# A change to a kernel

A Trainium2 kernel in raw Bass. Each change is traced through the code before it is run; then its result is given, and at the end why.

## The inputs

From the reference program:

~~~python
D_MODEL = 1024
BATCH = 1
SEQ = 1024
DEPTH = 2
DEC_BATCH = 1
DEC_SEQ = 256
PAST_LEN = 128
N_MIXERS = 2
N_ATTN_LAYERS = (DEPTH + 1) // 2
N_SSM_LAYERS = DEPTH // 2
GROUP_PATTERNS = ((128, 1), (512, 4), (2048, 16))
N_ATT_GROUPS = len(GROUP_PATTERNS)
HEADS_PER_GROUP = 16
HEAD_DIM = 64
ATT_WIDTH = HEADS_PER_GROUP * HEAD_DIM
ATT_IN_COLS = N_ATT_GROUPS * 3 * ATT_WIDTH + ATT_WIDTH
ROPE_THETA = 10000.0
SSM_WIDTH = D_MODEL
SSM_GROUP = 16
SSM_GROUPS = SSM_WIDTH // SSM_GROUP
SSM_STATE = 64
SSM_CHUNK = 128
DT_MIN = 0.001
DT_MAX = 0.1
NORM_EPS = 1e-6
kernel_name = "hybrid_dilated_attn_s5_encoder"
~~~

The reference program's inputs, by name, type and shape:

~~~text
x_prompt: float32 [1, 1024, 1024]
x_sample: float32 [1, 256, 1024]
attn_norm: float32 [1, 1024]
attn_w_in: float32 [1, 1024, 10240]
attn_w_out: float32 [1, 1024, 1024]
ssm_norm: float32 [1, 1024]
ssm_w_in: float32 [1, 1024, 2048]
ssm_a_re: float32 [1, 2, 64, 64]
ssm_a_im: float32 [1, 2, 64, 64]
ssm_log_step: float32 [1, 2, 64]
ssm_b_re: float32 [1, 2, 64, 64, 16]
ssm_b_im: float32 [1, 2, 64, 64, 16]
ssm_c_re: float32 [1, 2, 64, 16, 64]
ssm_c_im: float32 [1, 2, 64, 16, 64]
ssm_d: float32 [1, 1024]
ssm_w_glu: float32 [1, 1024, 1024]
ssm_b_glu: float32 [1, 1024]
ssm_w_out: float32 [1, 1024, 1024]
final_norm: float32 [1024]
~~~

## The kernel

This version passes the check below. Parts that the changes do not touch are left out, as marked.

~~~python
import math
from contextlib import ExitStack, contextmanager
import concourse.bass as bass
from concourse import mybir
F32 = mybir.dt.float32
F32R = mybir.dt.float32r
ALU = mybir.AluOpType
ACT = mybir.ActivationFunctionType
AX = mybir.AxisListType
P = 128
D = 1024
KT = D // P
PROMPT, SAMPLE = 1024, 256
TOK = PROMPT + SAMPLE
TILES = TOK // P
PT = PROMPT // P
GROUPS = 3
HEADS = 16
# ... lines 19 to 25 left out
CHUNKS = ((0, 512), (512, 512), (1024, 256))
BIG = 1e30
SG, SC, SS = 64, 16, 64
L = 8
NC = TOK // L
PC, SCH = PROMPT // L, SAMPLE // L
GB = 8
NB = SG // GB
SCOLS = NC + 2
TWO_PI = 6.283185307179586
POWER_TASKS = 2 * NB
# ... lines 37 to 60 left out
    first = len(value_blocks(g)) - 2
# ... lines 62 to 70 left out
    return own + [(PROMPT, P), (PROMPT + P, P)]
# ... lines 72 to 77 stand in the diff
        return self.ctx.enter_context(self.nc.sbuf_tensor(f"{self.stage}_{name}", shape, dt))
# ... lines 79 to 93 stand in the diff
    pe.matmul(out, lh, rl, start=False, stop=False)
    return pe.matmul(out, ll, rh, start=False, stop=last)
# ... lines 96 to 107 left out
    hi, lo = hT
# ... lines 109 to 113 left out
        g = m.sb("gain", [P, D])
        ident = m.sb("ident", [P, P])
# ... lines 116 to 120 left out
        const_in = m.sem("const_in")
        x_in = [m.sem(f"x_in{b}") for b in range(2)]
        squared, rooted, inverted = m.sem("squared"), m.sem("rooted"), m.sem("inverted")
        normed, turned, hi_out, lo_out = m.sem("normed"), m.sem("turned"), m.sem("hi_out"), m.sem("lo_out")
        block = ctx.enter_context(m.block())
        @block.sync
        def _(sp):
            sp.dma_start(g[:], gain).then_inc(const_in, 16)
            sp.dma_start(ident[:], ident_d).then_inc(const_in, 16)
            for i in range(TILES):
                if i >= 2:
                    sp.wait_ge(normed, i - 1)
                sp.dma_start(xt[:, i % 2], x[i * P:(i + 1) * P, :]).then_inc(x_in[i % 2], 16)
# ... lines 134 to 177 left out
        def _(pe):
            pe.wait_ge(const_in, 32)
            for i in range(TILES):
                pe.wait_ge(normed, i + 1)
                for h in range(2):
                    if i >= 2:
                        pe.wait_ge(lo_out, 2 * (i - 2) + h + 1)
                    for k in range(4):
                        last = pe.transpose(banks[:, 2 * (i % 2) + h, k * P:(k + 1) * P],
                                            hn[:, i % 2, (4 * h + k) * P:(4 * h + k + 1) * P], ident[:])
                    last.then_inc(turned, 1)
# ... lines 189 to 193 left out
K_TILE, Q_TILE, V_TILE = range(3)
def chunk_slot(c):
    return (CHUNK_MMS * (c + 1) - 1) // PER_SLOT
def attend_stage(nc, w_att, tables, masks_d, ident_d, hT, o_scratch, st_scratch, ab_d, seeds, placed_d):
    with ExitStack() as ctx:
        m = Mem(nc, ctx, "att")
        raw = m.sb("raw", [P, 2, KT, P])
        wh = m.sb("wh", [P, 3, KT, P], F32R)
        wl = m.sb("wl", [P, 3, KT, P], F32R)
        rope = m.sb("rope", [P, 2, TOK])
        mask = m.sb("mask", [P, MASK_COLS])
        ident = m.sb("ident", [P, P])
# ... lines 206 to 218 left out
        st = m.sb("stats", [P, TILES, HEADS, 2])
        pj = m.ps("pj", [P, 3, 512])
# ... lines 221 to 223 left out
        const_in = m.sem("const_in")
        raw_in = [m.sem(f"raw_in{b}") for b in range(2)]
        w_hi, w_lo = m.sem("w_hi"), m.sem("w_lo")
# ... lines 227 to 229 left out
        scored, masked, expd, turned, turn_out, summed, o_out = (
            m.sem(n) for n in ("scored", "masked", "expd", "turned", "turn_out", "summed", "o_out"))
# ... lines 232 to 234 left out
        block = ctx.enter_context(m.block())
# ... lines 236 to 246 left out
        def _(sp):
            def raw_load(n):
                if n >= 2:
                    sp.wait_ge(w_hi, n - 1)
                    sp.wait_ge(w_lo, n - 1)
                sp.dma_start(raw[:, n % 2], w_att[n // 3, n % 3]).then_inc(raw_in[n % 2], 16)
# ... lines 253 to 275 left out
            def load_seed(task):
                kind, b = divmod(task, NB)
                if task >= 1:
                    sp.wait_ge(pool_step, POWER_END[task - 1])
                    kind1, b1 = divmod(task - 1, NB)
                    sp.dma_start(placed_d[kind1][b1], place[:].rearrange("p r g t c -> p r g (t c)"))\
                      .then_inc(place_stored, 16)
                if task < POWER_TASKS:
                    sp.dma_start(seed[:], seeds[kind][:, :, b * GB:(b + 1) * GB]).then_inc(seed_in, 16)
# ... lines 285 to 298 left out
            for att, proj in steps():
                if proj is not None and proj + 1 < UNITS:
# ... lines 301 to 314 stand in the diff
            sp.wait_ge(place_stored, 16 * POWER_TASKS)
            sp.wait_ge(o_stored, 16 * 3 * UNITS)
            sp.wait_ge(st_stored, 16 * 3 * GROUPS)
# ... lines 318 to 577 left out
def combine_stage(nc, w_z, ident_d, hT, o_scratch, st_scratch, y_scratch, placed_f, f_scratch):
    W = 512
    NH = W // HD
# ... lines 581 to 587 stand in the diff
        ft = m.sb("ft", [P, 4, 2, P])
        wh = m.sb("wh", [P, 2, KT, W], F32R)
        wl = m.sb("wl", [P, 2, KT, W], F32R)
        st = m.sb("stats", [P, TILES, GROUPS, HEADS, 2])
# ... lines 592 to 596 left out
        ident = m.sb("ident", [P, P])
# ... lines 598 to 601 left out
        zb = m.ps("z", [P, 2, 512])
# ... lines 603 to 609 stand in the diff
        w_hi, w_lo, z_done, gated, turned, yt_out, shares, exps, mul, mul2, y_done = (
            m.sem(n) for n in ("w_hi", "w_lo", "z_done", "gated", "turned", "yt_out", "shares", "exps", "mul",
                               "mul2", "y_done"))
        block = ctx.enter_context(m.block())
        def heads(half):
# ... lines 615 to 624 stand in the diff
                    sp.wait_ge(y_done, n - 1)
                for g in range(GROUPS):
                    sp.dma_start(o[:, n % 2, g], o_scratch[g][i * P:(i + 1) * P, W * half:W * half + W])\
                      .then_inc(o_in[n % 2], 16)
            for k in range(2 * KT):
# ... lines 630 to 637 stand in the diff
                if n - 2 < FT:
# ... lines 639 to 651 left out
            for b in range(2):
# ... lines 653 to 662 stand in the diff
                if n < STEPS:
                    act.wait_ge(z_done, n + 1)
# ... lines 665 to 670 stand in the diff
                        act.wait_ge(yt_stored[(n - 1) % 2], 16 * ((n - 1) // 2))
                    act.copy(yt[:, (n - 1) % 2], tb[:, (n - 1) % 2]).then_inc(yt_out, 1)
                if 1 <= n <= FT:
# ... lines 674 to 676 left out
                    for h in range(2):
                        act.copy(ft[:, 2 * h:2 * h + 2], fb[:, h].rearrange("p (g r n) -> p g r n", g=2, r=2))\
# ... lines 679 to 688 stand in the diff
            dve.tensor_tensor(total[:], top[:], st[:, :, 2, :, 0], ALU.min).then_inc(shares, 1)
# ... lines 690 to 707 left out
            for n in range(STEPS):
# ... lines 709 to 718 left out
                dve.tensor_tensor(o[:, n % 2, 0], o[:, n % 2, 0], o[:, n % 2, 2], ALU.add).then_inc(mul, 1)
                dve.wait_ge(mul, 4 * n + 4)
                dve.wait_ge(gated, n + 1)
# ... lines 722 to 727 stand in the diff
            for n in range(STEPS):
                half, i = divmod(n, TILES)
                pool.wait_ge(o_in[n % 2], 48 * (n // 2 + 1))
                v = o[:, n % 2, 2].rearrange("p (h d) -> p h d", d=HD)
                w = share[:, 2, i, heads(half)].unsqueeze(2).to_broadcast([P, NH, HD])
# ... lines 733 to 739 stand in the diff
                    if n >= 2:
                        pe.wait_ge(gated, n - 1)
                    for k in range(KT):
                        if i == 0:
                            pe.wait_ge(w_lo, KT * half + k + 1)
                        tok = slice(i * P, (i + 1) * P)
                        last = split_products(pe, zb[:, n % 2], (hT[0][:, k, tok], hT[1][:, k, tok]),
# ... lines 747 to 752 stand in the diff
# ... lines 753 to 756 left out
                if 1 <= n <= FT:
# ... lines 758 to 760 left out
# ... lines 761 to 773 stand in the diff
        xr = m.sb("x", [P, 2, D])
        s = m.sb("sum", [P, 2, D])
        hn = m.sb("hn", [P, 2, D])
        junk = m.sb("junk", [P, D])
        g = m.sb("gain", [P, D])
        eps = m.sb("eps", [P, 1])
        ss, rms = (m.sb(n, [P, TILES]) for n in ("sumsq", "rms"))
# ... lines 781 to 790 stand in the diff
# ... lines 791 to 793 left out
# ... lines 794 to 802 stand in the diff
                    sp.wait_ge(added, i - 1)
# ... lines 804 to 815 stand in the diff
                if res_out is not None:
                    sp.wait_ge(added, i + 1)
                    sp.dma_start(res_out[i * P:(i + 1) * P, :], s[:, i % 2]).then_inc(s_stored[i % 2], 16)
# ... lines 819 to 829 left out
        def _(act):
            def tile_hi(i):
                act.wait_ge(y_in[i % 2], 16 * (i // 2 + 1))
                if i >= 2:
# ... lines 834 to 842 stand in the diff
                if i >= 1:
                    act.wait_ge(squared, i)
                act.activation(junk[:], s[:, i % 2], ACT.Square, accum_out=ss[:, i:i + 1]).then_inc(squared, 1)
# ... lines 846 to 858 left out
        def _(dve):
            def tile_lo(i):
                dve.wait_ge(y_hi, i + 1)
# ... lines 862 to 870 stand in the diff
                dve.wait_ge(summed, i + 1)
                dve.wait_ge(x_in[i % 2], 16 * (i // 2 + 1))
# ... lines 873 to 883 left out
                if i >= 2:
                    if turning:
                        dve.wait_ge(turned, 2 * (i - 1))
                    else:
# ... lines 888 to 905 stand in the diff
                                                  (wh[:, k, cols], wl[:, k, cols]), k == 0, k == KT - 1)
# ... lines 907 to 912 stand in the diff
# ... lines 913 to 934 left out
        const_in = m.sem("const_in")
        v, finished, stored = m.sem("vector_steps"), m.sem("finished"), m.sem("stored")
# ... lines 937 to 949 left out
            def _(sp):
                for dst, src in ((are[:], "a_re"), (aim[:], "a_im"), (ls[:], "log_step"), (br[:], "b_re"), (bi[:], "b_im"),
                                 (cc[:, 0], "c_re"), (cc[:, 1], "c_im")):
                    sp.dma_start(dst, a[src]).then_inc(const_in, 16)
                sp.wait_ge(finished, 1)
                sp.dma_start(ab_scratch, small[:, 11:13]).then_inc(stored, 16)
                sp.dma_start(bb_scratch, bb[:]).then_inc(stored, 16)
                sp.dma_start(c0_scratch, cc[:]).then_inc(stored, 16)
                sp.dma_start(decay_scratch, dec[:]).then_inc(stored, 16)
                sp.wait_ge(stored, 64)
# ... lines 960 to 1038 left out
                dve.tensor_copy(dec[:, :, 1, 1], im).then_inc(finished, 1)
# ... lines 1040 to 1046 stand in the diff
    with ExitStack() as ctx:
        m = Mem(nc, ctx, "front")
        hh = m.sb("hh", [P, KT, TOK], F32R)
        hl = m.sb("hl", [P, KT, TOK], F32R)
        raw = m.sb("raw", [P, 2, KT, P])
        wh = m.sb("wh", [P, 2, KT, P], F32R)
        wl = m.sb("wl", [P, 2, KT, P], F32R)
        ot = m.sb("ot", [P, TOK])
        ub = m.sb("ub", [P, GB * NC])
        fm = m.sb("f", [P, 2, QG * 2 * P])
# ... lines 1057 to 1062 stand in the diff
        kk = fm[0:SC, 1, 0:QG * TAPS * SC].rearrange("p (g n) -> p g n", g=QG)
        bk, ck = (ub[:, j * 2 * QG * SC:(j + 1) * 2 * QG * SC].rearrange("p (r g c) -> p r g c", r=2, g=QG)
                  for j in range(2))
        sk = ub[0:SC, 4 * QG * SC:5 * QG * SC].rearrange("p (g c) -> p g c", g=QG)
# ... lines 1067 to 1072 stand in the diff
                                                                         "dec_in", "step"))
        k_in, k_done, k_out, k_skip, k_stored = (m.sem(n) for n in ("k_in", "k_done", "k_out", "k_skip", "k_stored"))
        block = ctx.enter_context(m.block())
# ... lines 1076 to 1093 stand in the diff
                    sp.wait_ge(k_skip, q)
                b, h = divmod(q, 2)
                g = slice(QG * q, QG * q + QG)
                sp.dma_start(ek, e_scratch[b, :, :, QG * h:QG * h + QG]).then_inc(k_in, 16)
# ... lines 1098 to 1157 stand in the diff
                        act.copy(dst, src.rearrange("p (n s) -> p n s", s=L)).then_inc(out, 1)
                    else:
                        act.activation(ot[:, lo:lo + cnt], src, ACT.Silu).then_inc(out, 1)
                    q = kernels_after(n, c)
# ... lines 1162 to 1168 stand in the diff
                                 [:, :, 0:(L - 1) * SC]).then_inc(k_out, 1)
                if 1 <= n <= NB:
                    for g in range(GB * (n - 1), GB * n):
                        act.wait_ge(left, g + 1)
                        src = part(g, slice(0, 64))
                        act.copy(st[0:64, g, :, 1:1 + PC], src[:, :, 0:PC]).then_inc(fwd, 1)
                        act.copy(st[0:64, g, :, PC + 2:SCOLS], src[:, :, PC:NC]).then_inc(fwd, 1)
        @block.gpsimd
# ... lines 1177 to 1184 stand in the diff
                    w_split(n + 1)
                for c in range(len(CHUNKS)):
                    q = kernels_after(n, c)
                    if q is not None:
                        pool.wait_ge(k_out, 2 * (q + 1))
                        tap0 = kk[:, :, (L - 1) * SC:L * SC]
                        pool.tensor_tensor(tap0, tap0, sk, ALU.add).then_inc(k_skip, 1)
        @block.vector
        def _(dve):
# ... lines 1194 to 1200 stand in the diff
                dve.tensor_copy(st[64:128, g, :, 1:1 + PC], src[:, :, 0:PC][:, :, ::-1]).then_inc(bwd, 1)
                dve.tensor_copy(st[64:128, g, :, PC + 2:SCOLS], src[:, :, PC:NC][:, :, ::-1]).then_inc(bwd, 1)
# ... lines 1203 to 1220 left out
                dve.tensor_tensor(cur, cur, b, ALU.add).then_inc(step, 1)
# ... lines 1222 to 1228 stand in the diff
                        pe.wait_ge(f_in[j // QG], 16 * (b + 1))
# ... lines 1230 to 1256 left out
            for n in range(NT):
                pe.wait_ge(w_lo, n + 1)
                for c, (lo, cnt) in enumerate(CHUNKS):
# ... lines 1260 to 1267 left out
                    last.then_inc(done, 1)
                    if kernels_after(n, c) is not None:
# ... lines 1270 to 1276 stand in the diff
        mm = m.sb("m", [P, 2, GB, P])
        e = m.sb("e", [P, 2, 2, GB, L * SC])
        en = m.sb("entering", [P, 2, 4, 2, NC])
        yb = m.sb("y", [P, 2, GB, NC])
        py = m.ps("y_ps", [P, 4, 512])
        w_in = [m.sem(f"w_in{b}") for b in range(2)]
        stored = [m.sem(f"stored{b}") for b in range(2)]
        fwd, bwd, done, out = (m.sem(n) for n in ("fwd", "bwd", "done", "out"))
        with m.block() as block:
            @block.sync
            def _(sp):
# ... lines 1288 to 1300 stand in the diff
                for b in range(NB):
                    if b + 2 < NB:
# ... lines 1303 to 1310 left out
            def _(pool):
                for q in range(SG // 4):
                    if q >= 2:
                        pool.wait_ge(done, 4 * (q - 1))
                    g = slice(4 * q, 4 * q + 4)
                    pool.tensor_copy(en[0:64, q % 2, :, :, 0:PC], st[0:64, g, :, 0:PC]).then_inc(fwd, 1)
                    pool.tensor_copy(en[0:64, q % 2, :, :, PC:NC], st[0:64, g, :, PC + 1:SCOLS - 1]).then_inc(fwd, 1)
            @block.vector
            def _(dve):
                for q in range(SG // 4):
                    if q >= 2:
                        dve.wait_ge(done, 4 * (q - 1))
                    g = slice(4 * q, 4 * q + 4)
                    dve.tensor_copy(en[64:128, q % 2, :, :, 0:PC], st[64:128, g, :, 0:PC][:, :, :, ::-1])\
                       .then_inc(bwd, 1)
                    dve.tensor_copy(en[64:128, q % 2, :, :, PC:NC], st[64:128, g, :, PC + 1:SCOLS - 1][:, :, :, ::-1])\
                       .then_inc(bwd, 1)
            @block.scalar
            def _(act):
                for g in range(SG):
                    b = g // GB
# ... lines 1332 to 1344 stand in the diff
                    pe.matmul(o, mm[:, b % 2, j], u[:, b % 2, j], start=True, stop=False)
                    if g % 4 == 0:
                        pe.wait_ge(fwd, 2 * (g // 4 + 1))
                        pe.wait_ge(bwd, 2 * (g // 4 + 1))
                    for ri in range(2):
# ... lines 1350 to 1356 stand in the diff
        gl = m.sb("gl", [P, KT, TOK], F32R)
# ... lines 1358 to 1363 stand in the diff
        sg = m.sb("sg", [P, TOK])
# ... lines 1365 to 1384 stand in the diff
                sp.wait_ge(mul, 3 * (n + 1))
                sp.dma_start(dest[:, :, n].rearrange("i p t -> p i t"), sg[:].rearrange("p (i t) -> p i t", t=P))\
                  .then_inc(stored, 16)
                if n + 1 < KT:
                    sp.dma_start(z[:], z_scratch[n + 1]).then_inc(z_in, 16)
            sp.wait_ge(stored, 16 * KT)
        @block.scalar
        def _(act):
            act.wait_ge(raw_in, 16)
# ... lines 1394 to 1407 stand in the diff
                        act.wait_ge(stored, 16 * n)
# ... lines 1409 to 1414 left out
        def _(dve):
            dve.wait_ge(w_hi, 1)
# ... lines 1417 to 1423 stand in the diff
                    dve.tensor_tensor(wl[:], raw[:], f(wh[:]), ALU.subtract).then_inc(w_lo, 1)
                dve.wait_ge(z_in, 16 * (n + 1))
                if n == 0:
                    dve.wait_ge(lo_, KT)
                else:
                    dve.wait_ge(mul, 3 * n)
                dve.tensor_tensor(ge[:], f(gh[:, n]), f(gl[:, n]), ALU.add).then_inc(mul, 1)
                dve.wait_ge(sig, 3 * (n + 1))
                dve.wait_ge(mul, 3 * n + 1)
# ... lines 1433 to 1453 stand in the diff
        o_scratch = [dram(f"o_scratch{g}", [TOK, D]) for g in range(GROUPS)]
        st_scratch = [dram(f"st_scratch{g}", [TOK, 2 * HEADS]) for g in range(GROUPS)]
        y_scratch = dram("y_scratch", [TILES, P, KT, P])
        x1_scratch = dram("x1_scratch", [TOK, D])
# ... lines 1458 to 1461 left out
        decay_scratch = dram("decay_scratch", [P, SG, 2, 2])
# ... lines 1463 to 1470 stand in the diff
        parameter_stage(nc, a, ab_scratch, bb_scratch, c0_scratch, decay_scratch)
        with ExitStack() as held:
            hT = tuple(held.enter_context(nc.sbuf_tensor(n, [P, KT, TOK], F32R)) for n in ("hT_hi", "hT_lo"))
# ... lines 1474 to 1477 left out
        out_stage(nc, "mix", y_scratch, a["w_out"], a["x"], a["ssm_norm"], x1_scratch, h2_scratch, a["ident"])
# ... lines 1479 to 1488 stand in the diff
    def per_state(v):
# ... lines 1490 to 1493 left out
    w_in = x["attn_w_in"][0]
# ... lines 1495 to 1508 left out
        "w_glu": tiles(x["ssm_w_glu"][0], P),
        "w_out2": tiles(x["ssm_w_out"][0], D)[0],
# ... lines 1511 to 1536 left out
~~~

## The check

Each version is built for the chip and then run in the instruction-level simulator with its race detector on. The run must end, and the outputs must be finite and agree with the reference within bounds. A version can fail by a data race, a semaphore race, a deadlock, NaN or inf, wrong values, a read of memory that it has not written, or a refusal by the build. The simulator fills memory that was never written with NaN and refuses most reads of bytes that still belong to an earlier tile.

## Change 1, to the kernel above

~~~diff
--- before.py
+++ after.py
@@ -72,6 +72,7 @@
 def f(ap):
     return ap.bitcast(F32)
 class Mem:
+    zeroed = []
     def __init__(self, nc, ctx, stage):
         self.nc, self.ctx, self.stage, self.sems = nc, ctx, stage, []
     def sb(self, name, shape, dt=F32):
@@ -79,15 +80,21 @@
     def ps(self, name, shape):
         return self.ctx.enter_context(self.nc.psum_tensor(f"{self.stage}_{name}", shape, F32))
     def sem(self, name):
-        self.sems.append(self.ctx.enter_context(self.nc.semaphore(f"{self.stage}_{name}")))
+        self.sems.append(self.nc.alloc_semaphore(f"{self.stage}_{name}"))
         return self.sems[-1]
     @contextmanager
     def block(self):
-        with self.nc.Block() as block:
+        with self.nc.Block(no_gpsimd_drain=True) as block:
             yield block
-        for sem in self.sems:
-            self.nc.gpsimd.sem_clear(sem)
-        self.nc.all_engine_barrier()
+        for sem in Mem.zeroed:
+            self.nc.release_semaphore(sem)
+        numbers = sorted(sem.num for sem in self.sems)
+        first = numbers[0]
+        for a, b in zip(numbers, numbers[1:] + [None]):
+            if b != a + 1:
+                self.nc.gpsimd.sem_clear(range(first, a + 1))
+                first = b
+        Mem.zeroed = self.sems
 def split_products(pe, out, lhs, rhs, first, last):
     (lh, ll), (rh, rl) = lhs, rhs
     pe.matmul(out, lh, rh, start=first, stop=False)
@@ -301,14 +308,14 @@
                     raw_load(3 * (proj + 1) + K_TILE)
                 if proj is None:
                     break
-                if proj <= POWER_TASKS:
-                    load_seed(proj)
                 if proj + 1 < UNITS:
                     raw_load(3 * (proj + 1) + Q_TILE)
                 swap(proj, K_TILE)
                 if proj + 1 < UNITS:
                     raw_load(3 * (proj + 1) + V_TILE)
                 swap(proj, Q_TILE)
+                if proj <= POWER_TASKS:
+                    load_seed(proj)
                 if att is not None:
                     store(att)
             store(UNITS - 1)
@@ -581,7 +588,7 @@
     STEPS = 2 * TILES
     with ExitStack() as ctx:
         m = Mem(nc, ctx, "comb")
-        RAW = 4
+        RAW = 8
         FT = 2 * NB
         raw = m.sb("raw", [P, RAW, W])
         fpre = m.sb("fpre", [P, 2, 4, P])
@@ -603,7 +610,7 @@
         tb = m.ps("turn", [P, 2, 512])
         fb = m.ps("f_turn", [P, 2, 512])
         const_in = m.sem("const_in")
-        raw_in = [m.sem(f"raw_in{b}") for b in range(4)]
+        raw_in = [m.sem(f"raw_in{b}") for b in range(RAW)]
         fpre_in, f_turned, f_out, f_stored = (m.sem(n) for n in ("fpre_in", "f_turned", "f_out", "f_stored"))
         o_in = [m.sem(f"o_in{b}") for b in range(2)]
         yt_stored = [m.sem(f"yt_stored{b}") for b in range(2)]
@@ -615,10 +622,6 @@
             return slice(NH * half, NH * half + NH)
         @block.sync
         def _(sp):
-            sp.dma_start(ident[:], ident_d).then_inc(const_in, 16)
-            for g in range(GROUPS):
-                sp.dma_start(st[:, :, g].rearrange("p i h s -> p i (h s)"),
-                             st_scratch[g].rearrange("(i p) c -> p i c", p=P)).then_inc(const_in, 16)
             def o_load(n):
                 half, i = divmod(n, TILES)
                 if n >= 2:
@@ -630,8 +633,13 @@
                 if k >= RAW:
                     sp.wait_ge(w_lo, k - RAW + 1)
                 sp.dma_start(raw[:, k % RAW], w_z[k // KT, :, k % KT]).then_inc(raw_in[k % RAW], 16)
-                if k < 2:
-                    o_load(k)
+                if k == KT - 1:
+                    sp.dma_start(ident[:], ident_d).then_inc(const_in, 16)
+                    for g in range(GROUPS):
+                        sp.dma_start(st[:, :, g].rearrange("p i h s -> p i (h s)"),
+                                     st_scratch[g].rearrange("(i p) c -> p i c", p=P)).then_inc(const_in, 16)
+                    o_load(0)
+                    o_load(1)
             for n in range(2, STEPS + 2):
                 if n < STEPS:
                     o_load(n)
@@ -653,10 +661,11 @@
                 sp.wait_ge(yt_stored[b], 16 * STEPS // 2)
         @block.scalar
         def _(act):
-            act.wait_ge(const_in, 64)
-            for k in range(2 * KT):
+            def w_split(k):
                 act.wait_ge(raw_in[k % RAW], 16 * (k // RAW + 1))
                 act.copy(wh[:, k // KT, k % KT], raw[:, k % RAW]).then_inc(w_hi, 1)
+            for k in range(KT):
+                w_split(k)
             act.wait_ge(shares, 3 + GROUPS)
             act.activation(part[:], share[:], ACT.Exp).then_inc(exps, 1)
             for n in range(STEPS + 1):
@@ -665,6 +674,8 @@
                     if n >= 2:
                         act.wait_ge(y_done, n - 1)
                     act.activation(gate[:, n % 2], zb[:, n % 2], ACT.Silu).then_inc(gated, 1)
+                if n < KT:
+                    w_split(KT + n)
                 if n >= 1:
                     act.wait_ge(turned, n)
                     if n >= 3:
@@ -679,10 +690,12 @@
                            .then_inc(f_out, 1)
         @block.vector
         def _(dve):
-            for k in range(2 * KT):
+            def w_split(k):
                 dve.wait_ge(w_hi, k + 1)
                 dve.tensor_tensor(wl[:, k // KT, k % KT], raw[:, k % RAW], f(wh[:, k // KT, k % KT]), ALU.subtract)\
                    .then_inc(w_lo, 1)
+            for k in range(KT):
+                w_split(k)
             dve.wait_ge(const_in, 64)
             dve.tensor_tensor(top[:], st[:, :, 0, :, 0], st[:, :, 1, :, 0], ALU.min).then_inc(shares, 1)
             dve.wait_ge(shares, 1)
@@ -722,6 +735,8 @@
                 if n >= 2:
                     dve.wait_ge(turned, n - 1)
                 dve.tensor_tensor(y[:, n % 2], o[:, n % 2, 0], gate[:, n % 2], ALU.mult).then_inc(y_done, 1)
+                if n < KT:
+                    w_split(KT + n)
         @block.gpsimd
         def _(pool):
             pool.wait_ge(shares, 6 + 3 * GROUPS)
@@ -733,7 +748,6 @@
                 pool.tensor_tensor(v, v, w, ALU.mult).then_inc(mul2, 1)
         @block.tensor
         def _(pe):
-            pe.wait_ge(const_in, 64)
             for n in range(STEPS + 1):
                 if n < STEPS:
                     half, i = divmod(n, TILES)
@@ -747,6 +761,8 @@
                                               (wh[:, half, k], wl[:, half, k]), k == 0, k == KT - 1)
                     last.then_inc(z_done, 1)
                 if n >= 1:
+                    if n == 1:
+                        pe.wait_ge(const_in, 64)
                     pe.wait_ge(y_done, n)
                     if n >= 3:
                         pe.wait_ge(yt_out, n - 2)
@@ -761,13 +777,18 @@
                     for j in range(8):
                         last = pe.transpose(fb[:, j // 4, (j % 4) * P:(j % 4 + 1) * P], fpre[:, j % 2, j // 2], ident[:])
                     last.then_inc(f_turned, 1)
-def out_stage(nc, name, src, w_d, res, gain, res_out, dest, ident_d):
+def out_stage(nc, name, src, w_d, res, gain, res_out, dest, ident_d, split_w=None):
     with ExitStack() as ctx:
         m = Mem(nc, ctx, name)
         turning = ident_d is not None
-        raw = m.sb("raw", [P, 2, D])
-        wh = m.sb("wh", [P, KT, D], F32R)
-        wl = m.sb("wl", [P, KT, D], F32R)
+        if split_w is None:
+            raw = m.sb("raw", [P, KT, D])
+            wh = m.sb("wh", [P, KT, D], F32R)
+            wl = m.sb("wl", [P, KT, D], F32R)
+            raw_in = [m.sem(f"raw_in{k}") for k in range(KT)]
+            w_hi, w_lo = m.sem("w_hi"), [m.sem(f"w_lo{b}") for b in range(2)]
+        else:
+            wh, wl = split_w
         yt = m.sb("yt", [P, 2, KT, P])
         yh = m.sb("yh", [P, 2, KT, P], F32R)
         yl = m.sb("yl", [P, 2, KT, P], F32R)
@@ -781,10 +802,10 @@
         rinv = m.sb("rinv", [P, 6, TILES])
         ob = m.ps("out", [P, 2, 2, 512])
         const_in = m.sem("const_in")
-        raw_in, y_in, x_in, s_stored, d_stored = ([m.sem(f"{n}{b}") for b in range(2)] for n in
-                                                 ("raw_in", "y_in", "x_in", "s_stored", "d_stored"))
-        w_hi, w_lo, y_hi, y_lo, summed, added, squared, rooted, inverted, normed = (
-            m.sem(n) for n in ("w_hi", "w_lo", "y_hi", "y_lo", "summed", "added", "squared", "rooted", "inverted",
+        y_in, x_in, s_stored, d_stored = ([m.sem(f"{n}{b}") for b in range(2)] for n in
+                                                 ("y_in", "x_in", "s_stored", "d_stored"))
+        y_hi, y_lo, summed, added, squared, rooted, inverted, normed = (
+            m.sem(n) for n in ("y_hi", "y_lo", "summed", "added", "squared", "rooted", "inverted",
                                "normed"))
         if turning:
             ident = m.sb("ident", [P, P])
@@ -794,9 +815,6 @@
         block = ctx.enter_context(m.block())
         @block.sync
         def _(sp):
-            sp.dma_start(g[:], gain).then_inc(const_in, 16)
-            if turning:
-                sp.dma_start(ident[:], ident_d).then_inc(const_in, 16)
             def tile_load(i):
                 if i >= 2:
                     sp.wait_ge(y_lo, i - 1)
@@ -804,12 +822,13 @@
                 sp.dma_start(yt[:, i % 2], src[i]).then_inc(y_in[i % 2], 16)
                 sp.dma_start(xr[:, i % 2], res[i * P:(i + 1) * P, :]).then_inc(x_in[i % 2], 16)
             tile_load(0)
-            for k in range(KT):
-                if k >= 2:
-                    sp.wait_ge(w_hi, k - 1)
-                    sp.wait_ge(w_lo, k - 1)
-                sp.dma_start(raw[:, k % 2], w_d[:, k]).then_inc(raw_in[k % 2], 16)
+            if split_w is None:
+                for k in range(KT):
+                    sp.dma_start(raw[:, k], w_d[:, k]).then_inc(raw_in[k], 16)
             tile_load(1)
+            sp.dma_start(g[:], gain).then_inc(const_in, 16)
+            if turning:
+                sp.dma_start(ident[:], ident_d).then_inc(const_in, 16)
             for i in range(TILES):
                 if i + 2 < TILES:
                     tile_load(i + 2)
@@ -834,9 +853,10 @@
                     act.wait_ge(summed, i - 1)
                 act.copy(yh[:, i % 2], yt[:, i % 2]).then_inc(y_hi, 1)
             tile_hi(0)
-            for k in range(KT):
-                act.wait_ge(raw_in[k % 2], 16 * (k // 2 + 1))
-                act.copy(wh[:, k], raw[:, k % 2]).then_inc(w_hi, 1)
+            if split_w is None:
+                for k in range(KT):
+                    act.wait_ge(raw_in[k], 16)
+                    act.copy(wh[:, k], raw[:, k]).then_inc(w_hi, 1)
             tile_hi(1)
             for i in range(TILES):
                 act.wait_ge(added, i + 1)
@@ -862,9 +882,10 @@
                 dve.tensor_tensor(yl[:, i % 2], yt[:, i % 2], f(yh[:, i % 2]), ALU.subtract).then_inc(y_lo, 1)
             dve.memset(eps[:], EPS).then_inc(inverted, 1)
             tile_lo(0)
-            for k in range(KT):
-                dve.wait_ge(w_hi, k + 1)
-                dve.tensor_tensor(wl[:, k], raw[:, k % 2], f(wh[:, k]), ALU.subtract).then_inc(w_lo, 1)
+            if split_w is None:
+                for k in range(0, KT, 2):
+                    dve.wait_ge(w_hi, k + 1)
+                    dve.tensor_tensor(wl[:, k], raw[:, k], f(wh[:, k]), ALU.subtract).then_inc(w_lo[0], 1)
             tile_lo(1)
             dve.wait_ge(const_in, 32 if turning else 16)
             for i in range(TILES):
@@ -888,18 +909,22 @@
                         dve.wait_ge(d_stored[i % 2], 16 * (i // 2))
                 dve.scalar_tensor_tensor(out=hn[:, i % 2], in0=s[:, i % 2], scalar=rinv[:, 0, i:i + 1], in1=g[:],
                                          op0=ALU.mult, op1=ALU.mult).then_inc(normed, 1)
+        if split_w is None:
+            @block.gpsimd
+            def _(pool):
+                for k in range(1, KT, 2):
+                    pool.wait_ge(w_hi, k + 1)
+                    pool.tensor_tensor(wl[:, k], raw[:, k], f(wh[:, k]), ALU.subtract).then_inc(w_lo[1], 1)
         @block.tensor
         def _(pe):
-            if turning:
-                pe.wait_ge(const_in, 32)
             for i in range(TILES + 1):
                 if i < TILES:
                     pe.wait_ge(y_lo, i + 1)
                     if i >= 2:
                         pe.wait_ge(added, i - 1)
                     for k in range(KT):
-                        if i == 0:
-                            pe.wait_ge(w_lo, k + 1)
+                        if i == 0 and split_w is None:
+                            pe.wait_ge(w_lo[k % 2], k // 2 + 1)
                         for h in range(2):
                             cols = slice(512 * h, 512 * h + 512)
                             last = split_products(pe, ob[:, i % 2, h], (yh[:, i % 2, k], yl[:, i % 2, k]),
@@ -907,6 +932,8 @@
                     last.then_inc(summed, 1)
                 if turning and i >= 1:
                     j = i - 1
+                    if j == 0:
+                        pe.wait_ge(const_in, 32)
                     pe.wait_ge(normed, j + 1)
                     for h in range(2):
                         if j >= 2:
@@ -1040,7 +1067,7 @@
 QG = 4
 TAPS = 2 * L - 1
 def ssm_front_stage(nc, w_d, h_scratch, skip_d, f_scratch, e_scratch, bb_scratch, c0_scratch, decay_scratch,
-                    u_scratch, z_scratch, kernel_scratch, st):
+                    u_scratch, z_scratch, m_scratch, st):
     NT = 2 * KT
     KERNEL_TILE = NB + 1
     HALVES = SG // QG
@@ -1057,6 +1084,7 @@
         dec = m.sb("decay", [P, SG, 2, 2])
         t1 = m.sb("t1", [P, SG, 2, 2])
         t2 = m.sb("t2", [P, SG, 2, 2])
+        hraw = st[:].rearrange("p g r n -> p (g r n)")[:, 0:TILES * D].rearrange("p (i k t) -> p i k t", i=TILES, k=KT)
         u = ub[:].rearrange("p (g n) -> p g n", g=GB)
         fh = fm[:].rearrange("p b (g r n) -> p b g r n", g=QG, r=2)
         ek = fm[:, 0].rearrange("p (r g n) -> p r g n", r=2, g=QG)
@@ -1067,6 +1095,7 @@
         pj = m.ps("pj", [P, 3, 512])
         ps = m.ps("states_ps", [P, 4, 512])
         raw_in, f_in = ([m.sem(f"{n}{b}") for b in range(2)] for n in ("raw_in", "f_in"))
+        h_in = [m.sem(f"h_in{i}") for i in range(TILES)]
         h_hi, h_lo, w_hi, w_lo, done, out, stored = (m.sem(n) for n in ("h_hi", "h_lo", "w_hi", "w_lo", "done", "out",
                                                                         "stored"))
         u_in, left, fwd, bwd, zeroed, dec_in, step = (m.sem(n) for n in ("u_in", "left", "fwd", "bwd", "zeroed",
@@ -1076,18 +1105,12 @@
         def kernels_after(n, c):
             q = len(CHUNKS) * (n - KERNEL_TILE) + c
             return q if 0 <= q < HALVES else None
-        def w_piece(n):
-            return 0 if n == 0 else TILES + n
         @block.sync
         def _(sp):
-            def raw_load(piece, src):
-                if piece >= 2:
-                    last = piece - 2
-                    if last == 0 or last > TILES:
-                        sp.wait_ge(w_lo, 1 if last == 0 else last - TILES + 1)
-                    else:
-                        sp.wait_ge(h_lo, last)
-                sp.dma_start(raw[:, piece % 2], src).then_inc(raw_in[piece % 2], 16)
+            def w_load(n):
+                if n >= 2:
+                    sp.wait_ge(w_lo, n - 1)
+                sp.dma_start(raw[:, n % 2], w_d[n]).then_inc(raw_in[n % 2], 16)
             def kernel_load(q):
                 if q >= 1:
                     sp.wait_ge(k_done, q)
@@ -1098,60 +1121,61 @@
                 sp.dma_start(bk, bb_scratch[:, :, g]).then_inc(k_in, 16)
                 sp.dma_start(ck, c0_scratch[:, :, g]).then_inc(k_in, 16)
                 sp.dma_start(sk, skip_d[:, g]).then_inc(k_in, 16)
-            raw_load(0, w_d[0])
+            w_load(0)
             for i in range(TILES):
-                raw_load(1 + i, h_scratch[i])
-            raw_load(w_piece(1), w_d[1])
+                sp.dma_start(hraw[:, i], h_scratch[i]).then_inc(h_in[i], 16)
+            w_load(1)
             sp.dma_start(dec[:], decay_scratch).then_inc(dec_in, 16)
             for n in range(NT):
                 if n + 2 < NT:
-                    raw_load(w_piece(n + 2), w_d[n + 2])
+                    w_load(n + 2)
                 for c in range(len(CHUNKS)):
                     q = kernels_after(n, c)
                     if q is not None:
                         sp.wait_ge(k_skip, q + 1)
-                        sp.dma_start(kernel_scratch[:, QG * q:QG * q + QG], kk).then_inc(k_stored, 16)
+                        for s in range(L):
+                            sp.dma_start(m_scratch[s * SC:(s + 1) * SC, QG * q:QG * q + QG],
+                                         kk[:, :, (L - 1 - s) * SC:(2 * L - 1 - s) * SC]).then_inc(k_stored, 16)
                         if q + 1 < HALVES:
                             kernel_load(q + 1)
                 sp.wait_ge(out, 3 * (n + 1))
                 if n < NB:
-                    sp.dma_start(u_scratch[n], ot[:].rearrange("p (s n) -> p s n", s=L)).then_inc(stored, 16)
+                    for j in range(GB):
+                        sp.dma_start(u_scratch[n, :, :, j].rearrange("s c n -> c s n"),
+                                     ot[j * SC:(j + 1) * SC].rearrange("p (s n) -> p s n", s=L)).then_inc(stored, 16)
                     for h in range(2):
                         if n >= 1:
                             sp.wait_ge(left, GB * (n - 1) + QG * (h + 1))
                         sp.dma_start(fh[:, h], f_scratch[n, :, QG * h:QG * h + QG]).then_inc(f_in[h], 16)
-                    sp.wait_ge(stored, 16 * (n + 1))
-                    for s in range(L):
-                        sp.dma_start(u[s * SC:(s + 1) * SC], u_scratch[n, :, s].rearrange("(g c) n -> c g n", c=SC))\
-                          .then_inc(u_in, 16)
+                    sp.wait_ge(stored, 16 * GB * (n + 1))
+                    sp.dma_start(u, u_scratch[n].rearrange("s c g n -> (s c) g n")).then_inc(u_in, 16)
                 else:
                     sp.dma_start(z_scratch[n - KT], ot[:]).then_inc(stored, 16)
                 if n == NB:
                     sp.wait_ge(left, SG)
                     kernel_load(0)
-            sp.wait_ge(stored, 16 * NT)
-            sp.wait_ge(k_stored, 16 * HALVES)
+            sp.wait_ge(stored, 16 * (GB * NB + NT - NB))
+            sp.wait_ge(k_stored, 16 * L * HALVES)
         def part(g, rows):
             return ps[rows, g % 4, 0:2 * NC].rearrange("p (r n) -> p r n", r=2)
         @block.scalar
         def _(act):
             def w_split(n):
-                piece = w_piece(n)
-                act.wait_ge(raw_in[piece % 2], 16 * (piece // 2 + 1))
+                act.wait_ge(raw_in[n % 2], 16 * (n // 2 + 1))
                 if n >= 2:
                     act.wait_ge(done, 3 * (n - 1))
-                act.copy(wh[:, n % 2], raw[:, piece % 2]).then_inc(w_hi, 1)
+                act.copy(wh[:, n % 2], raw[:, n % 2]).then_inc(w_hi, 1)
             w_split(0)
             for i in range(TILES):
-                act.wait_ge(raw_in[(i + 1) % 2], 16 * ((i + 1) // 2 + 1))
-                act.copy(hh[:, :, i * P:(i + 1) * P], raw[:, (i + 1) % 2]).then_inc(h_hi, 1)
+                act.wait_ge(h_in[i], 16)
+                act.copy(hh[:, :, i * P:(i + 1) * P], hraw[:, i]).then_inc(h_hi, 1)
             for n in range(NT):
                 if n + 1 < NT:
                     w_split(n + 1)
                 for c, (lo, cnt) in enumerate(CHUNKS):
                     act.wait_ge(done, 3 * n + c + 1)
                     if n >= 1 and c == 0:
-                        act.wait_ge(stored, 16 * n)
+                        act.wait_ge(stored, 16 * (GB * min(n, NB) + max(n - NB, 0)))
                     src = pj[:, c, 0:cnt]
                     if n < NB:
                         dst = ot[:].rearrange("p (s n) -> p n s", s=L)[:, lo // L:(lo + cnt) // L]
@@ -1162,7 +1186,7 @@
                     if q is not None:
                         act.wait_ge(k_done, q + 1)
                         if q >= 1:
-                            act.wait_ge(k_stored, 16 * q)
+                            act.wait_ge(k_stored, 16 * L * q)
                         act.copy(kk[:, :, (L - 1) * SC:], ps[0:SC, 0].rearrange("p (g n) -> p g n", g=QG))\
                            .then_inc(k_out, 1)
                         act.copy(kk[:, :, 0:(L - 1) * SC], ps[0:SC, 1].rearrange("p (g n) -> p g n", g=QG)
@@ -1177,8 +1201,9 @@
         def _(pool):
             def w_split(n):
                 pool.wait_ge(w_hi, n + 1)
-                pool.tensor_tensor(wl[:, n % 2], raw[:, w_piece(n) % 2], f(wh[:, n % 2]), ALU.subtract).then_inc(w_lo, 1)
+                pool.tensor_tensor(wl[:, n % 2], raw[:, n % 2], f(wh[:, n % 2]), ALU.subtract).then_inc(w_lo, 1)
             w_split(0)
+            pool.wait_ge(h_lo, TILES)
             pool.memset(st[:, :, :, 0:PC + 2:PC + 1], 0.0).then_inc(zeroed, 1)
             for n in range(NT):
                 if n + 1 < NT:
@@ -1194,7 +1219,7 @@
             for i in range(TILES):
                 dve.wait_ge(h_hi, i + 1)
                 cols = slice(i * P, (i + 1) * P)
-                dve.tensor_tensor(hl[:, :, cols], raw[:, (i + 1) % 2], f(hh[:, :, cols]), ALU.subtract).then_inc(h_lo, 1)
+                dve.tensor_tensor(hl[:, :, cols], hraw[:, i], f(hh[:, :, cols]), ALU.subtract).then_inc(h_lo, 1)
             for g in range(SG):
                 dve.wait_ge(left, g + 1)
                 src = part(g, slice(64, 128))
@@ -1222,7 +1247,7 @@
         @block.tensor
         def _(pe):
             def leaving(b):
-                pe.wait_ge(u_in, 16 * L * (b + 1))
+                pe.wait_ge(u_in, 16 * (b + 1))
                 for j in range(GB):
                     g = GB * b + j
                     if j % QG == 0:
@@ -1270,7 +1295,7 @@
                         kernels(kernels_after(n, c))
                 if 1 <= n <= NB:
                     leaving(n - 1)
-def ssm_back_stage(nc, u_scratch, e_scratch, kernel_scratch, st, y_scratch):
+def ssm_back_stage(nc, u_scratch, e_scratch, m_scratch, st, y_scratch):
     with ExitStack() as ctx:
         m = Mem(nc, ctx, "back")
         u = m.sb("u", [P, 2, GB, NC])
@@ -1288,13 +1313,8 @@
                 def w_load(b):
                     if b >= 2:
                         sp.wait_ge(done, GB * (b - 1))
-                    for s in range(L):
-                        rows = slice(s * SC, (s + 1) * SC)
-                        sp.dma_start(mm[rows, b % 2], kernel_scratch[:, b * GB:(b + 1) * GB,
-                                                                     (L - 1 - s) * SC:(2 * L - 1 - s) * SC])\
-                          .then_inc(w_in[b % 2], 16)
-                        sp.dma_start(u[rows, b % 2], u_scratch[b, :, s].rearrange("(g c) n -> c g n", c=SC))\
-                          .then_inc(w_in[b % 2], 16)
+                    sp.dma_start(u[:, b % 2], u_scratch[b].rearrange("s c g n -> (s c) g n")).then_inc(w_in[b % 2], 16)
+                    sp.dma_start(mm[:, b % 2], m_scratch[:, b * GB:(b + 1) * GB]).then_inc(w_in[b % 2], 16)
                     sp.dma_start(e[:, b % 2], e_scratch[b]).then_inc(w_in[b % 2], 16)
                 w_load(0)
                 w_load(1)
@@ -1332,13 +1352,13 @@
                     act.wait_ge(done, g + 1)
                     if b >= 2 and g % GB == 0:
                         act.wait_ge(stored[b % 2], 16 * L * (b // 2))
-                    act.copy(yb[:, b % 2, g % GB], py[:, g % 4, 0:NC]).then_inc(out, 1)
+                    act.activation(yb[:, b % 2, g % GB], py[:, g % 4, 0:NC], ACT.Gelu_apprx_tanh).then_inc(out, 1)
             @block.tensor
             def _(pe):
                 for g in range(SG):
                     b, j = divmod(g, GB)
                     if j == 0:
-                        pe.wait_ge(w_in[b % 2], 16 * (2 * L + 1) * (b // 2 + 1))
+                        pe.wait_ge(w_in[b % 2], 48 * (b // 2 + 1))
                     if g >= 4:
                         pe.wait_ge(out, g - 3)
                     o = py[:, g % 4, 0:NC]
@@ -1350,7 +1370,7 @@
                         last = pe.matmul(o, e[:, b % 2, ri, j], en[:, (g // 4) % 2, g % 4, ri],
                                          start=False, stop=(ri == 1))
                     last.then_inc(done, 1)
-def glu_stage(nc, w_d, bias_d, y_scratch, z_scratch, dest):
+def glu_stage(nc, w_d, bias_d, y_scratch, z_scratch, dest, next_w, next_hl):
     with ExitStack() as ctx:
         m = Mem(nc, ctx, "glu")
         gh = m.sb("gh", [P, KT, TOK], F32R)
@@ -1358,6 +1378,7 @@
         yb = m.sb("y", [P, 2, L, NC])
         ge = m.sb("gelu", [P, TOK])
         raw = m.sb("raw", [P, KT, P])
+        nraw = m.sb("nraw", [P, D])
         wh = m.sb("wh", [P, KT, P], F32R)
         wl = m.sb("wl", [P, KT, P], F32R)
         bias = m.sb("bias", [P, KT])
@@ -1365,20 +1386,24 @@
         z = m.sb("z", [P, TOK])
         pj = m.ps("pj", [P, 2, 3, 512])
         const_in, raw_in, z_in = m.sem("const_in"), m.sem("raw_in"), m.sem("z_in")
+        next_in, next_hi, next_lo = m.sem("next_in"), m.sem("next_hi"), m.sem("next_lo")
         y_in = [m.sem(f"y_in{b}") for b in range(2)]
-        act_g, hi, lo_, w_hi, w_lo, done, sig, mul, stored = (
-            m.sem(n) for n in ("act_g", "hi", "lo", "w_hi", "w_lo", "done", "sig", "mul", "stored"))
+        hi, lo_, w_hi, w_lo, done, sig, mul, stored = (
+            m.sem(n) for n in ("hi", "lo", "w_hi", "w_lo", "done", "sig", "mul", "stored"))
         block = ctx.enter_context(m.block())
         @block.sync
         def _(sp):
             sp.dma_start(bias[:], bias_d).then_inc(const_in, 16)
             sp.dma_start(raw[:], w_d[0]).then_inc(raw_in, 16)
-            sp.dma_start(z[:], z_scratch[0]).then_inc(z_in, 16)
             for b in range(NB):
                 if b >= 2:
-                    sp.wait_ge(act_g, b - 1)
+                    sp.wait_ge(lo_, b - 1)
                 sp.dma_start(yb[:, b % 2], y_scratch[b]).then_inc(y_in[b % 2], 16)
+            sp.dma_start(z[:], z_scratch[0]).then_inc(z_in, 16)
             for n in range(KT):
+                if n >= 1:
+                    sp.wait_ge(next_lo, n)
+                sp.dma_start(nraw[:], next_w[:, n]).then_inc(next_in, 16)
                 if n + 1 < KT:
                     sp.wait_ge(w_lo, n + 1)
                     sp.dma_start(raw[:], w_d[n + 1]).then_inc(raw_in, 16)
@@ -1394,14 +1419,11 @@
             act.copy(wh[:], raw[:]).then_inc(w_hi, 1)
             for b in range(NB):
                 act.wait_ge(y_in[b % 2], 16 * (b // 2 + 1))
-                if b >= 1:
-                    act.wait_ge(lo_, b)
-                act.activation(ge[:].rearrange("p (n t) -> p t n", t=L), yb[:, b % 2], ACT.Gelu_apprx_tanh)\
-                   .then_inc(act_g, 1)
-                act.wait_ge(act_g, b + 1)
-                act.copy(gh[:, b], ge[:]).then_inc(hi, 1)
+                act.copy(gh[:, b].rearrange("p (n t) -> p t n", t=L), yb[:, b % 2]).then_inc(hi, 1)
             act.wait_ge(const_in, 16)
             for n in range(KT):
+                act.wait_ge(next_in, 16 * (n + 1))
+                act.copy(next_hl[0][:, n], nraw[:]).then_inc(next_hi, 1)
                 for c, (lo, cnt) in enumerate(CHUNKS):
                     act.wait_ge(done, 3 * n + c + 1)
                     if n >= 1:
@@ -1417,7 +1439,8 @@
             dve.tensor_tensor(wl[:], raw[:], f(wh[:]), ALU.subtract).then_inc(w_lo, 1)
             for b in range(NB):
                 dve.wait_ge(hi, b + 1)
-                dve.tensor_tensor(gl[:, b], ge[:], f(gh[:, b]), ALU.subtract).then_inc(lo_, 1)
+                dve.tensor_tensor(gl[:, b].rearrange("p (n t) -> p t n", t=L), yb[:, b % 2],
+                                  f(gh[:, b]).rearrange("p (n t) -> p t n", t=L), ALU.subtract).then_inc(lo_, 1)
             for n in range(KT):
                 if n + 1 < KT:
                     dve.wait_ge(w_hi, n + 2)
@@ -1433,21 +1456,34 @@
                 dve.tensor_tensor(ge[:], ge[:], z[:], ALU.mult).then_inc(mul, 1)
                 dve.wait_ge(mul, 3 * n + 2)
                 dve.tensor_tensor(sg[:], sg[:], ge[:], ALU.mult).then_inc(mul, 1)
+        @block.gpsimd
+        def _(pool):
+            for n in range(KT):
+                pool.wait_ge(next_hi, n + 1)
+                pool.tensor_tensor(next_hl[1][:, n], nraw[:], f(next_hl[0][:, n]), ALU.subtract).then_inc(next_lo, 1)
         @block.tensor
         def _(pe):
-            for n in range(KT):
+            def product(n, c, k):
+                lo, cnt = CHUNKS[c]
+                cols = slice(lo, lo + cnt)
+                last = split_products(pe, pj[:, n % 2, c, 0:cnt], (wh[:, k], wl[:, k]),
+                                      (gh[:, k, cols], gl[:, k, cols]), k == 0, k == KT - 1)
+                if k == KT - 1:
+                    last.then_inc(done, 1)
+            pe.wait_ge(w_lo, 1)
+            for k in range(KT):
+                pe.wait_ge(lo_, k + 1)
+                for c in range(len(CHUNKS)):
+                    product(0, c, k)
+            for n in range(1, KT):
                 pe.wait_ge(w_lo, n + 1)
-                for c, (lo, cnt) in enumerate(CHUNKS):
+                for c in range(len(CHUNKS)):
                     if n >= 2:
                         pe.wait_ge(sig, 3 * (n - 2) + c + 1)
-                    cols = slice(lo, lo + cnt)
                     for k in range(KT):
-                        if n == 0:
-                            pe.wait_ge(lo_, k + 1)
-                        last = split_products(pe, pj[:, n % 2, c, 0:cnt], (wh[:, k], wl[:, k]),
-                                              (gh[:, k, cols], gl[:, k, cols]), k == 0, k == KT - 1)
-                    last.then_inc(done, 1)
+                        product(n, c, k)
 def build(nc, a, y_out):
+    Mem.zeroed = []
     with ExitStack() as ctx:
         def dram(name, shape):
             return nc.dram_tensor(name, shape, F32, kind="Internal").ap()
@@ -1463,8 +1499,8 @@
         placed_f = dram("placed_f", [NB, P, 2, GB, L * SC])
         f_scratch = dram("f_scratch", [NB, P, GB, 2, P])
         e_scratch = dram("e_scratch", [NB, P, 2, GB, L * SC])
-        kernel_scratch = dram("kernel_scratch", [SC, SG, TAPS * SC])
-        u_scratch = dram("u_scratch", [NB, P, L, NC])
+        m_scratch = dram("m_scratch", [P, SG, P])
+        u_scratch = dram("u_scratch", [NB, L, SC, GB, NC])
         ys_scratch = dram("ys_scratch", [NB, P, L, NC])
         z_scratch = dram("z_scratch", [KT, P, TOK])
         y2_scratch = dram("y2_scratch", [TILES, P, KT, P])
@@ -1479,10 +1515,12 @@
         with ExitStack() as held:
             st = held.enter_context(nc.sbuf_tensor("states", [P, SG, 2, SCOLS], F32))
             ssm_front_stage(nc, a["w_ssm"], h2_scratch, a["skip"], f_scratch, e_scratch, bb_scratch, c0_scratch,
-                            decay_scratch, u_scratch, z_scratch, kernel_scratch, st)
-            ssm_back_stage(nc, u_scratch, e_scratch, kernel_scratch, st, ys_scratch)
-        glu_stage(nc, a["w_glu"], a["b_glu"], ys_scratch, z_scratch, y2_scratch)
-        out_stage(nc, "final", y2_scratch, a["w_out2"], x1_scratch, a["final_norm"], None, y_out, None)
+                            decay_scratch, u_scratch, z_scratch, m_scratch, st)
+            ssm_back_stage(nc, u_scratch, e_scratch, m_scratch, st, ys_scratch)
+        with ExitStack() as held:
+            w_out2 = tuple(held.enter_context(nc.sbuf_tensor(n, [P, KT, D], F32R)) for n in ("w_out2_hi", "w_out2_lo"))
+            glu_stage(nc, a["w_glu"], a["b_glu"], ys_scratch, z_scratch, y2_scratch, a["w_out2"], w_out2)
+            out_stage(nc, "final", y2_scratch, None, x1_scratch, a["final_norm"], None, y_out, None, w_out2)
 def lay_out(np, x):
     def tiles(w, n):
         return np.ascontiguousarray(w.reshape(KT, P, -1, n).transpose(2, 1, 0, 3))
~~~

### Trace

1. The diff in order.
- `Mem`: semaphores come from `alloc_semaphore`, `Block(no_gpsimd_drain=True)`, range clears, no barrier after the clear, release one stage later.
- Attend: `load_seed(proj)` moves behind both swaps.
- Combine: `RAW` 4 to 8; ident, stats and first `o` loads move behind weight 7; second weight half split inside the step loops.
- `out_stage`: `raw` grows to eight slots, `w_lo` splits into two semaphores, Pool takes odd k, optional `split_w`.
- Front: `hraw` is a view of `st`; `u_scratch` relaid; `m_scratch` replaces `kernel_scratch`.
- Back: three loads per batch, Gelu in the PSUM copy.
- GLU: no Gelu, k-outer first product, next stage's weights split through `nraw`.

2. Semaphore reuse. Could stage k+1 use a number while Pool still clears it? Stage k's numbers stay allocated while k+1 allocates; `release_semaphore` for them runs only after block k+1. Pool issues the clears of k before its own work in block k+1, so the end of that block stands before k+2 can reuse them. For numbers such as 5,6,9 the loop clears 5..6, sets `first = 9`, then clears 9..9. `build` resets `Mem.zeroed`. Closed.

3. The seed move. `load_seed(16)` still runs if proj reaches 16, and the task order is unchanged. A cycle would need a swap or a raw load that waits on Pool work behind the seed. The swap and Pool lines are left out.

4. Combine. `raw` is 8*512*4 = 16384 bytes, 8192 more than before; several buffers are left out, so no total can be formed. SP loads k=0..7 without a wait, then ident, three stats and `o` 0,1, then k=8 waits `w_lo` 1. DVE splits 0..7 before it waits `const_in` 64, so no cycle. ScalarE splits 8+n after `gated` n+1, and DVE splits 8+n after `y_done` n+1: weight 15 is split at n=7. TensorE needs the second half at n=10. ScalarE at n=2 waits `y_done` 1, which DVE issues ahead of its split 8, whose `w_hi` 9 came from ScalarE at n=0. PE first uses ident at n=1, behind its new `const_in` wait. No gap there.

5. `out_stage` with its own weights. Even k go to DVE: `w_lo[0]` reaches 4; odd k to Pool: `w_lo[1]` reaches 4. PE waits `w_lo[k % 2] >= k // 2 + 1`: k=7 waits `w_lo[1]` 4. Each raw slot is loaded once on its own semaphore. Pool's operands are SBUF, as the Trainium skill's PSUM page requires for GpSimd. DVE's `const_in` wait and PE's wait at j == 0 cover gain and ident, which SP issues before loop waits. With `split_w`, every use of `raw`, `w_hi` and `w_lo` is guarded.

6. Front, `hraw`. `st` holds 64*2*162 = 20736 words per partition, and the view takes 10*8*128 = 10240. Does something write `st` too soon? Pool's memset waits `h_lo` 10, which depends only on loads, ScalarE and DVE, so it cannot hang. The state copies wait `left`; `left` 1 follows `u_in` 16, `out` 3 and the projection's third chunk. That chunk multiplies the last tokens of `hl`; its wait is in the left-out lines 1260 to 1267, which the diff does not alter. The old raw slots were shared by h and w; now w n waits `w_lo` n-1, and `raw_in[n%2]` reaches 16*(n//2+1). Consistent.

7. Front, u and kernels. Eight stores per n send `ot[16j:16j+16]` as c,s,n to `u_scratch[n,:,:,j]` permuted to c,s,n, shape 16x8x160. SP waits 128(n+1) before one load of `(s c) g n`, which matches the former row s*16+c. One DMA, so `u_in` is 16(b+1). At n=9 ScalarE waits 16*(64+1) = 1040; the final wait is 16*72 = 1152. Overwriting `u` at n=1 stands behind `left` 8. Kernel stores: 16x4x128 to rows 16s.., from `kk` columns (7-s)*16 to (15-s)*16, the former back-stage slice. ScalarE rewrites `kk` after 128q; the total is 2048 = 16*8*16. All bytes of `m_scratch` are written: eight s, sixteen q.

8. Back. Three DMAs give 48 per use of a slot. Gelu moves ahead of a store that only rearranges, and it is elementwise, so values keep. ScalarE may read PSUM, and the `done`/`out` pair is unchanged.

9. GLU. The space is 65536 held, 81920 for `gh`/`gl`, 10240 for `yb`, 15360 for three token buffers, 16384 for raw, nraw, wh, wl, and 32: 189472 bytes, well below 208 KiB. A `yb` slot reloads after `lo_` b-1, meaning DVE finished split b-2, hence ScalarE too. `ge` is now first written by DVE after `lo_` 8. k-outer products keep three open groups in three distinct banks `pj[:, 0, c]`, so a `first_mm` in one leaves the others' bits alone, as the PSUM page says of zero regions. `done` rises 1,2,3 in c order at k=7.

10. GLU cycle check. SP at n waits `next_lo` n, loads nraw, then waits `w_lo` n+1 and `mul` 3(n+1). ScalarE at n waits `next_in` 16(n+1), issued once `mul` 3n has been met, all of which needs only ScalarE's trip n-1. At n=7 nraw is loaded without any ring. No deadlock.

11. End of GLU. Pool's n=7 subtraction raises `next_lo` to 8, but SP waits at most 7, and the final stage reads `w_out2_lo` with no weight wait. Is it ordered? Only the block's end stands there, with the gpsimd drain option off. Elsewhere Pool's printed results have consumers (`w_lo`, `fwd`, `k_skip`). The Trainium skill's PSUM page warns that a trailing sequencer instruction does not signal completion. Whether the end barrier itself still holds Pool until its work completes is not printed. The subtraction starts early in trip 7, before three activations, three DVE products and a store, so it would finish in time; a formal race depends on the builder.

12. Forecast. Counts, shapes and slots all agree. The riskiest access is the final read of `w_out2_lo` for k=7, closed only by `with self.nc.Block(no_gpsimd_drain=True) as block:` and its end barrier. No printed line makes it fail, so a pass is expected, with a race as the main alternative.

Verdict before the run: it passes the check (chance of passing: 68 in 100).

### Result

The version failed with a semaphore race.

~~~text
SemaphoreRace: Pool (I-27775) clears semaphore 243:glu_next_lo from 8 to 0 but is not ordered after these increments of it, which may then land after it:
  Pool (I-27143) (incremented it to 8)
~~~

## Trying a fix

Step 11 found it. Pool I-27143 is the n=7 subtraction that raises `next_lo` to 8; I-27775 is the range clear of semaphore 243. One cure is for an engine to wait for 8 before the block ends. SP can; the other printed Pool counters already have their last value awaited.

~~~diff
--- before.py
+++ after.py
@@ -1414,4 +1414,5 @@
                     sp.dma_start(z[:], z_scratch[n + 1]).then_inc(z_in, 16)
             sp.wait_ge(stored, 16 * KT)
+            sp.wait_ge(next_lo, KT)
         @block.scalar
         def _(act):
~~~

SP reaches the end of the block only after `next_lo` is 8, so both the clear and the final stage's read of `w_out2_lo` come after the last subtraction. `KT` is 8, and Pool's trip 7 needs only `next_hi` 8, so the wait adds no cycle and no memory. The remaining risk is a fault that this one hid, in the final stage or in output values, or a Pool counter in left-out lines. Chance of passing: 88 in 100.

The patched version passed the check.

The pass confirms that the wait on 8 suffices; the patched version was not run on a chip. It cures the fault: the clear and the final stage's reads of `w_out2_lo` both follow Pool's completed subtraction, by SP's wait and then the block's end, whose code is not printed. It gives up only Pool's freedom to finish after the block. "already have their last value awaited" is partly a guess: for `mul2` and `zeroed` no wait is printed, so it stands in left-out lines, if anywhere. For `pool_step` a wait on `POWER_END[task - 1]` is printed, but neither its increments nor the values of `POWER_END` are.

## Why change 1 failed

The message gives the rule: a clear must be ordered after every earlier increment of its semaphore, and for a compute instruction's increment issue by the same engine is not enough. Before the change, no printed line gave Pool work inside the block of `glu_stage`, and that block was opened by `self.nc.Block()`, without `no_gpsimd_drain=True`. Harm on a chip is unclear: SP's last store likely ends later, but no line of the failing version makes it so.

The trace in hindsight. Step 2 went wrong. It asked only whether a semaphore number could be reused while being cleared, and wrote "Closed". It never set the clear of a stage against that stage's own last Pool increments.

Step 11 then reached the right instruction, but applied the missing wait only to the later read of `w_out2_lo` and excused it by timing. Timing orders nothing. The line `numbers = sorted(sem.num for sem in self.sems)` puts `next_lo` in the cleared set, so the pair was visible.

That timing argument is also overstated: the first of the three DVE operations, `dve.tensor_tensor(ge[:], f(gh[:, n]), f(gl[:, n]), ALU.add)`, waits only for `z_in` 128 and `mul` 21 and may run before Pool's subtraction.

Step 12's "No printed line makes it fail" is false as well. The printed lines raise `next_lo` to 8, let SP wait for at most 7, and have Pool clear the semaphore after a block opened with `no_gpsimd_drain=True`.

The counts 189472 bytes, 1040, 1152 and 2048 recheck.

To carry over. A clear must be ordered after every earlier increment of its semaphore. Where a block ends without the GpSimd drain and its semaphores are cleared afterwards, compare each Pool-incremented semaphore's final value with the largest value that any engine waits for before the block ends. If no wait covers the final increment, look for another chain of waits that puts it before the clear. Without one, and without an explicit drain on Pool before the clear, the clear is unordered with a Pool compute instruction's increment, even on the same engine.
